# Semaphore naming for the output stores, and the wait at the end of the kernel

A Trainium2 kernel in Tile, reviewed for correctness before it was run.

## The reference

~~~python
import numpy as np
def setup_inputs():
    batch, seq, hidden, n_heads = (16, 512, 768, 12)
    head_dim = hidden // n_heads
    return {'x': np.random.randn(batch, seq, hidden).astype(np.float32), 'weight': np.random.randn(hidden, hidden).astype(np.float32), 'cos': np.random.randn(seq, head_dim).astype(np.float32), 'sin': np.random.randn(seq, head_dim).astype(np.float32), 'n_heads': n_heads}
def reference(x: np.ndarray, weight: np.ndarray, cos: np.ndarray, sin: np.ndarray, n_heads: int) -> np.ndarray:
    batch, seq, hidden = x.shape
    head_dim = hidden // n_heads
    y = np.matmul(x, weight)
    y = y.reshape(batch, seq, n_heads, head_dim)
    y1, y2 = (y[..., :head_dim // 2].copy(), y[..., head_dim // 2:].copy())
    cos_exp = cos[np.newaxis, :, np.newaxis, :].copy()
    sin_exp = sin[np.newaxis, :, np.newaxis, :].copy()
    cos1, cos2 = (cos_exp[..., :head_dim // 2].copy(), cos_exp[..., head_dim // 2:].copy())
    sin1, sin2 = (sin_exp[..., :head_dim // 2].copy(), sin_exp[..., head_dim // 2:].copy())
    out1 = y1 * cos1 - y2 * sin1
    out2 = y2 * cos2 + y1 * sin2
    out = np.concatenate([out1, out2], axis=-1)
    return out.reshape(batch, seq, hidden).astype(np.float32)
import numpy as _np_drawn
_drawn = setup_inputs
def setup_inputs():
    _np_drawn.random.seed(54217700)
    return _drawn()
~~~

## The kernel before

This version passed the check below.

~~~python
from contextlib import ExitStack
import numpy as np
import concourse.bass as bass
import concourse.tile as tile
from concourse import mybir
from concourse.bass import ds, ts
from concourse._compat import with_exitstack
FP32 = mybir.dt.float32
FP16 = mybir.dt.float16
MULT = mybir.AluOpType.mult
ADD = mybir.AluOpType.add
class Flow:
    def __init__(self, nc, tc):
        self.nc, self.tc = nc, tc
        self.eng = {
            "pe": nc.tensor, "dve": nc.vector, "act": nc.scalar,
            "pool": nc.gpsimd, "sp": nc.sync,
        }
        self.sems, self.count, self.known = {}, {}, {}
        self.wrote, self.readby = {}, {}
        self.seen = {e: {} for e in self.eng}
    def sem(self, name):
        if name not in self.sems:
            self.sems[name] = self.tc.alloc_semaphore("f_" + name)
            self.count[name] = 0
        return self.sems[name]
    def do(self, e, make, reads=(), writes=(), dma=None, tick=True, after=0):
        need = {}
        for k in reads:
            for s, v in self.wrote.get(k, {}).items():
                need[s] = max(need.get(s, 0), v)
        for k in writes:
            for d in (self.wrote, self.readby):
                for s, v in d.get(k, {}).items():
                    need[s] = max(need.get(s, 0), v)
        if e == "pe":
            need.pop("pe", None)
            if after:
                need["pe"] = after
        waits = self.settle(e, need)
        for s, v in waits[:-1]:
            self.eng[e].wait_ge(self.sem(s), v)
        i = make(self.eng[e])
        if waits:
            s, v = waits[-1]
            i.wait_op(self.sem(s), v, "sem-ge")
        name, step = (dma, 16) if dma else (e, 1)
        self.sem(name)
        at = self.count[name] + step
        if tick or dma:
            i.then_inc(self.sems[name], step)
            self.count[name] = at
            self.known[name, at] = dict(self.seen[e])
        for k in reads:
            d = self.readby.setdefault(k, {})
            d[name] = max(d.get(name, 0), at)
        for k in writes:
            self.wrote[k] = {name: at}
            self.readby[k] = {}
        return i
    def settle(self, e, need):
        seen = self.seen[e]
        left = [(s, v) for s, v in need.items() if seen.get(s, 0) < v]
        out = []
        for s, v in left:
            if any(
                (t, u) != (s, v) and self.known.get((t, u), {}).get(s, 0) >= v
                for t, u in left
            ):
                continue
            out.append((s, v))
        for s, v in left:
            seen[s] = max(seen.get(s, 0), v)
            for t, u in self.known.get((s, v), {}).items():
                seen[t] = max(seen.get(t, 0), u)
        return out
    def finish(self, e, keys):
        need = {}
        for k in keys:
            for d in (self.wrote, self.readby):
                for s, v in d.get(k, {}).items():
                    need[s] = max(need.get(s, 0), v)
        for s, v in self.settle(e, need):
            self.eng[e].wait_ge(self.sem(s), v)
@with_exitstack
def kernel_body(
    ctx: ExitStack,
    tc: tile.TileContext,
    x: bass.AP,
    weight: bass.AP,
    cos: bass.AP,
    sin: bass.AP,
    n_heads: int,
    out: bass.AP,
):
    ctx.enter_context(tc.tile_critical(no_gpsimd_drain=True))
    nc = tc.nc
    f = Flow(nc, tc)
    do = f.do
    P = nc.NUM_PARTITIONS
    B, S, H = x.shape
    NH = int(n_heads)
    D = H // NH
    HD = D // 2
    R = 32
    NQ = P // R
    NT = H // (2 * P)
    SB = S // P
    QB = 4
    NG = B * SB // QB
    NTILE = QB * NG
    CHUNKS = [(t, e) for t in range(NT) for e in range(2)]
    LAST = NG - 1
    BLOCKS = {}
    for g in range(5, 15):
        BLOCKS[g, 1] = "pool" if g % 2 == 0 and g >= 4 else "sp"
    def sbuf(name, shape, dt):
        return nc.alloc_sbuf_tensor(name, shape, dt).ap()
    NX, NB, NBH, NC, NCP, NXT, NXP, NOV = 10, 3, 3, 5, 2, 8, 4, 5
    ident = sbuf("ident", [P, P], FP16)
    csn = sbuf("csn", [P, 2, SB, D], FP32)
    w_raw = sbuf("w_raw", [P, NT, 2, H], FP32)
    w_sb = sbuf("w_sb", [P, NT, 2, H], FP16)
    xs_b = [sbuf(f"xs{i}", [P, H], FP32) for i in range(NX)]
    xb_b = [sbuf(f"xb{i}", [P, 2 * H], FP32) for i in range(NB)]
    xh_b = [sbuf(f"xh{i}", [P, 2 * H], FP16) for i in range(NBH)]
    xc_b = [sbuf(f"xc{i}", [P, H], FP16) for i in range(NC)]
    xd_b = [sbuf(f"xd{i}", [P, 2 * H], FP16) for i in range(NCP)]
    xt_b = [sbuf(f"xt{i}", [P, NT, 2, P], FP16) for i in range(NXT)]
    xp_b = [sbuf(f"xp{i}", [P, 2 * H], FP16) for i in range(NXP)]
    tq_mem = sbuf("tq", [P, 6144], FP32)
    cold = tq_mem[:, 0:256].bitcast(FP16)
    sin_sb = tq_mem[:, 6144 - SB * D : 6144].rearrange("p (r d) -> p r d", d=D)
    w_flat = w_raw.rearrange("p t e n -> p (t e n)")
    W_HOME = [f"wr{t}{h}" for t, h in CHUNKS]
    def products(at, n, lo, hi):
        mem, base, name = (tq_mem, at, "tq") if at < 6144 else (w_flat, at - 6144, "tw")
        keys = {f"{name}{c // 256}" for j in range(2)
                for c in range(base + j * n + lo, base + j * n + hi, 256)}
        v = mem[:, base : base + 2 * n].rearrange("p (j n) -> p j n", j=2)
        return v[:, :, lo:hi], sorted(keys)
    HOMES0, HOMES, HOMESL = (0, 1024, 3072, 4096), (6144, 0, 3072), (0, 1024, 2048, 3072, 4096, 5120)
    ov_b = [sbuf(f"ov{i}", [P, QB * H], FP32) for i in range(NOV)]
    py = nc.alloc_psum_tensor("py", [P, 6 * 512], FP32).ap()
    pt2 = nc.alloc_psum_tensor("pt", [P, 2, 512], FP32).ap()
    pt_b = [pt2[:, i] for i in range(2)]
    HP = P // 2
    def ring(name, n, state={}):
        k = state.get((id(f), name), 0)
        state[id(f), name] = k + 1
        return k % n
    def copy(e, o, i_):
        return lambda eng: (
            eng.copy(out=o, in_=i_) if e == "act" else eng.tensor_copy(out=o, in_=i_)
        )
    def where(i):
        g, s = divmod(i, QB)
        return QB * (g // SB) + s, g % SB
    def pair_of(i):
        return i // QB, (i % QB) // 2
    def is_block(i):
        return pair_of(i) in BLOCKS
    xs, xc, xT = {}, {}, {}
    def load(i, e="sp"):
        b, r = where(i)
        k = ring("xs", NX)
        xs[i] = k
        do(e, lambda eng: eng.dma_start(
            out=xs_b[k], in_=x[b].rearrange("(p r) h -> r p h", r=SB)[r]),
            writes=[f"xs{k}"], dma=f"xs{k}")
    def load_quarter(gh, q):
        g, h = gh
        b, r = where(g * QB + 2 * h)
        e = BLOCKS[gh]
        src = x[b : b + 2].rearrange("b (j a r) (q k) -> r q a (b j) k", r=SB, a=R, q=NQ)
        if q == 0:
            xs[gh] = ring("xh", NBH) if e == "pool" else ring("xb", NB)
        k = xs[gh]
        name = f"xh{k}" if e == "pool" else f"xb{k}"
        buf = xh_b[k] if e == "pool" else xb_b[k]
        dst = buf.rearrange("p (j k) -> p j k", j=2 * NQ)
        do(e, lambda eng: eng.dma_start(out=dst[ts(q, R)], in_=src[r, q]),
           writes=[f"{name}q{q}"], dma=name)
    wv = weight.rearrange("(p t e) n -> t e p n", t=NT, e=2)
    def load_w(c, e="sp"):
        t, h = c
        do(e, lambda eng: eng.dma_start(out=w_raw[:, t, h], in_=wv[t, h]),
           writes=[f"wr{t}{h}"], dma=f"w{t}{h}")
    def cast_w(c, e):
        t, h = c
        do(e, copy(e, w_sb[:, t, h], w_raw[:, t, h]),
           reads=[f"wr{t}{h}"], writes=[f"w{t}{h}"])
    def cast(i, e):
        k = xs[i]
        c = ring("xc", NC)
        xc[i] = c
        do(e, copy(e, xc_b[c].rearrange("p (t m e) -> p t m e", t=NT, e=2),
                   xs_b[k].rearrange("p (m t e) -> p t m e", t=NT, e=2)),
           reads=[f"xs{k}"], writes=[f"xc{c}"])
    def turn(i, e):
        c = xc[i]
        k = ring("pt", 2)
        z = ring("xt", NXT)
        src = xc_b[c].rearrange("p (t m e) -> p t e m", t=NT, e=2)
        pt = pt_b[k].bitcast(FP16)[:, 0:H].rearrange("p (t e m) -> p t e m", t=NT, e=2)
        for t, h in CHUNKS:
            do("pe", lambda eng: eng.transpose(pt[:, t, h, :], src[:, t, h, :], ident),
               reads=[f"xc{c}", "ident"], writes=[f"pt{k}"], tick=(t, h) == CHUNKS[-1])
        do(e, copy(e, xt_b[z], pt), reads=[f"pt{k}"], writes=[f"xt{z}"])
        xT[i] = (lambda t, h: xt_b[z][:, t, h, :], f"xt{z}")
    def turn_rows(i, e):
        c = xc[i]
        z = ring("xt", NXT)
        src = xc_b[c].rearrange("p (t m e) -> p t e m", t=NT, e=2)
        pts = [pt_b[r].bitcast(FP16)[:, 0 : H // 2].rearrange(
            "p (t e m) -> p t e m", t=NT, e=2) for r in range(2)]
        for t, h in CHUNKS:
            for r in range(2):
                rows = ts(r, HP)
                do("pe", lambda eng: eng.transpose(
                    pts[r][:, t, h, :], src[rows, t, h, :], ident[rows, rows]),
                    reads=[f"xc{c}", "ident"], writes=[f"pt{r}"], tick=(t, h) == CHUNKS[-1])
        do(e, copy(e, xt_b[z].rearrange("p t e (r m) -> p r (t e) m", r=2),
                   pt2.bitcast(FP16)[:, :, 0 : H // 2].rearrange("p r (c m) -> p r c m", m=HP)),
           reads=["pt0", "pt1"], writes=[f"xt{z}"])
        xT[i] = (lambda t, h: xt_b[z][:, t, h, :], f"xt{z}")
    def cast_pair(gh, e="act"):
        k = xs[gh]
        c = ring("xd", NCP)
        xc[gh] = c
        do(e, copy(e, xd_b[c].rearrange("p (t j e) -> p t j e", t=NT, e=2),
                   xb_b[k].rearrange("p (j t e) -> p t j e", t=NT, e=2)),
           reads=[f"xb{k}q{q}" for q in range(NQ)], writes=[f"xd{c}"])
    def turn_pair(gh):
        g, h = gh
        z = ring("xp", NXP)
        dst = xp_b[z].bitcast(FP32)
        if BLOCKS[gh] == "pool":
            k = xs[gh]
            src = xh_b[k].bitcast(FP32).rearrange("p (j t) -> p t j", t=NT)
            rd = [f"xh{k}q{q}" for q in range(NQ)]
        else:
            c = xc[gh]
            src, rd = xd_b[c].bitcast(FP32), [f"xd{c}"]
        v = xp_b[z].rearrange("p (t m e) -> p t e m", t=NT, e=2)
        do("dve", lambda eng: eng.transpose(out=dst, in_=src), reads=rd, writes=[f"xp{z}"])
        for s in (0, 1):
            xT[g * QB + 2 * h + s] = (
                lambda t, e, s=s: v[:, t, e, ts(s, P)], f"xp{z}")
    def units(g):
        if g < LAST:
            cut = [2560] if g == LAST - 1 else []
            at = [0, 512, 1536, 2048] + cut + [3072]
            return [(c, z, py[:, c:z], [f"ps{b}" for b in range(c // 512, z // 512)],
                     "dve" if (g, c) == (LAST - 1, 2560) else "pool")
                    for c, z in zip(at, at[1:])]
        u = [(c, c + 512, py[:, c : c + 512], [f"ps{c // 512}"], "pool")
             for c in range(0, 2048, 512)]
        if g == LAST:
            for k, (home, bank) in enumerate([
                (py[:, 2048:2304], "ps4"), (py[:, 2560:2816], "ps5"),
                (pt_b[0][:, 0:256], "pt0"), (pt_b[1][:, 0:256], "pt1"),
            ]):
                c = 2048 + 256 * k
                u.append((c, c + 256, home, [bank], "pool" if k < 3 else "dve"))
        return u
    def pieces(g, s):
        out_, lo = [], s * H
        for c0, c1, ps, banks, _ in units(g):
            step = 512 if len(banks) > 1 else c1 - c0
            for k, b in enumerate(banks):
                a, z = max(lo, c0 + k * step), min(lo + H, c0 + (k + 1) * step)
                if a < z:
                    out_.append((a, z, ps[:, a - c0 : z - c0], b))
        return out_
    def mm_piece(i, piece, c, start, stop, tick):
        g, s = divmod(i, QB)
        a, z, ps, bank = piece
        get, key = xT[i]
        t, h = c
        do("pe", lambda eng: eng.matmul(
            ps, get(t, h), w_sb[:, t, h, a - s * H : z - s * H], start=start, stop=stop),
            reads=[key, f"w{t}{h}"], writes=[bank], tick=tick)
    LAG = 1024
    closed = {}
    def walk(pair, r):
        g, h = divmod(pair, 2)
        for bank in ((0, 1, 2) if r == 0 else (2, 0, 1)):
            opens = (r == 0) == (bank < 2)
            lo = h * 1536 + bank * 512
            parts = [(lo, lo + 512)] if bank != 1 else [(lo, lo + 256), (lo + 256, lo + 512)]
            for a, z in parts:
                i = g * QB + a // H
                for c in CHUNKS:
                    yield z - a, (g, i, a, z, r, c, opens,
                                  opens and (a, c) == (lo, CHUNKS[0]),
                                  c == CHUNKS[-1], z == lo + 512)
    def one(g, i, a, z, r, c, opens, start, ends, whole):
        s, rows, (t, h), bank = i % QB, ts(r, HP), c, a // 512
        get, key = xT[i]
        after = closed[g, bank] if not opens and c == CHUNKS[0] else 0
        do("pe", lambda eng: eng.matmul(
            py[:, a:z], get(t, h)[rows], w_sb[rows, t, h, a - s * H : z - s * H],
            start=start, stop=not opens and ends and whole, skip_group_check=True),
            reads=[key, f"w{t}{h}"], writes=[f"ps{bank}"], tick=ends, after=after)
        if ends and whole and opens:
            closed[g, bank] = f.count["pe"]
        if ends and whole and not opens:
            ready.setdefault(g, set()).add(bank)
    ready, roped = {}, set()
    lines = [[], []]
    at = [0, LAG]
    def both(upto):
        while True:
            n = [(at[r], r) for r in (0, 1) if lines[r]]
            if not n or min(n)[0] >= upto:
                return
            r = min(n)[1]
            cols, what = lines[r].pop(0)
            at[r] += cols
            one(*what)
            g = what[0]
            for u in units(g):
                k = g, u[0]
                if k not in roped and {b for b in range(u[0] // 512, u[1] // 512)} <= ready.get(g, set()):
                    roped.add(k)
                    rope(g, u)
    ov_of = {}
    late, between, tq_of = [], [], [0]
    def rope(g, u):
        c0, c1, ps, banks, adder = u
        w, r = c1 - c0, g % SB
        nh = w // D
        whole = 0 < g < LAST - 1 and (g, c0 // 1536) != (LAST - 2, 1)
        if adder == "dve" and g == LAST:
            k = len(late)
            tq, keys = xs_b[k][:, 0 : 2 * w].rearrange("p (j n) -> p j n", j=2), [f"xs{k}"]
        elif 0 < g < LAST:
            lo = c0 % 1536
            if lo == 0:
                tq_of[0] = HOMES[ring("tq", len(HOMES))]
            tq, keys = products(tq_of[0], 1536, lo, lo + w)
            if tq_of[0] >= 6144:
                keys = keys + W_HOME
        else:
            homes = HOMESL if g else HOMES0
            tq, keys = products(homes[ring(f"tq{g}", len(homes))], w, 0, w)
        do("dve", lambda eng: eng.tensor_tensor(
            out=tq.rearrange("p j (h d) -> p j h d", d=D),
            in0=ps.rearrange("p (h d) -> p h d", d=D)
            .unsqueeze(1).broadcast_to((P, 2, nh, D)),
            in1=csn[:, :, r, :].unsqueeze(2).broadcast_to((P, 2, nh, D)),
            op=MULT), reads=banks + ["csn"], writes=keys)
        if g not in ov_of:
            ov_of[g] = ring("ov", NOV)
        o = ov_of[g]
        if whole:
            if c0 % 1536 == 0:
                return
            c0, w = c0 - 512, 1536
            tq, keys = products(tq_of[0], 1536, 0, 1536)
        def add():
            do(adder, lambda eng: eng.tensor_tensor(
                out=ov_b[o][:, ds(c0, w)].rearrange("p (h t d) -> p h t d", t=2, d=HD),
                in0=tq[:, 0].rearrange("p (h t d) -> p h t d", t=2, d=HD),
                in1=tq[:, 1].rearrange("p (h t d) -> p h t d", t=2, d=HD)[:, :, ::-1, :],
                op=ADD), reads=[q for q in keys if q not in W_HOME], writes=[f"ov{o}c{c}" for c in range(c0, c1, 64)])
        if adder == "dve":
            (late if g == LAST else between).append(add)
        else:
            add()
        if g == LAST and c0 == 0:
            for more in between:
                more()
    def store(g, c0, c1, e):
        o = ov_of[g]
        b, r = where(g * QB)
        s0, s1 = c0 // H, -(-c1 // H)
        dst = out.rearrange("b (p r) h -> r p b h", r=SB)[r, :, b + s0 : b + s1]
        src = ov_b[o].rearrange("p (b h) -> p b h", b=QB)[:, s0:s1]
        if (c1 - c0) % H:
            dst = dst[:, 0, c0 - s0 * H : c1 - s0 * H]
            src = src[:, 0, c0 - s0 * H : c1 - s0 * H]
        do(e, lambda eng: eng.dma_start(out=dst, in_=src),
           reads=[f"ov{o}c{c}" for c in range(c0, c1, 64)], dma=f"ov{o}_{c0}")
    do("dve", lambda eng: eng.memset(cold, 0.0), writes=["tq0"])
    do("pool", lambda eng: eng.memset(ident, 0.0), writes=["ident"])
    do("pool", lambda eng: eng.affine_select(
        out=ident, in_=ident, compare_op=mybir.AluOpType.not_equal, fill=1.0,
        base=0, pattern=[[-1, P]], channel_multiplier=1), writes=["ident"])
    order = [0, 1, "w0", 2, "w1", "w2", 3, "w3", "w4", "w5"]
    for k in order:
        if isinstance(k, int):
            load(k)
        else:
            load_w(CHUNKS[int(k[1])])
    do("sp", lambda eng: eng.dma_start(
        out=csn[:, 0], in_=cos.rearrange("(p r) d -> p r d", r=SB)), writes=["cos"], dma="cos")
    do("sp", lambda eng: eng.dma_start(
        out=sin_sb, in_=sin.rearrange("(p r) d -> p r d", r=SB)), writes=["tq23"], dma="sin")
    fetch, quarters = [], []
    soon = [p for p in sorted(BLOCKS) if BLOCKS[p] == "sp"]
    for i in range(QB, NTILE):
        if soon and i >= max(2, soon[0][0] - 1) * QB:
            quarters += [(soon[0], q) for q in (0, 2, 1, 3)]
            soon.pop(0)
        if not is_block(i):
            fetch.append(i)
            if quarters:
                fetch.append(quarters.pop(0))
        elif quarters and quarters[0][0] == pair_of(i):
            fetch.append(quarters.pop(0))
    fetched = [0]
    xs_used, xb_used = [0], [0]
    xs_sent, xb_sent = [4], [0]
    def pump():
        while fetched[0] < len(fetch):
            j = fetch[fetched[0]]
            if isinstance(j, int):
                if xs_sent[0] - xs_used[0] >= NX:
                    return
                load(j)
                xs_sent[0] += 1
            else:
                if j[1] == 0:
                    if xb_sent[0] - xb_used[0] >= NB:
                        return
                    xb_sent[0] += 1
                load_quarter(*j)
            fetched[0] += 1
    WARM = 12
    warmed = [0]
    def warm(k):
        for _ in range(k):
            b = warmed[0] % 6
            do("pe", lambda eng: eng.matmul(
                py[:, ts(b, 512)], cold[:, 0:P], cold, start=True, stop=warmed[0] < WARM - 6),
                reads=["tq0"], writes=[f"ps{b}"], tick=False)
            warmed[0] += 1
    def mm0(i, c):
        last = c == CHUNKS[-1]
        ps = pieces(0, i)
        for p in ps:
            a, z, _, bank = p
            stop = last and (z % 512 == 0)
            mm_piece(i, p, c, False, stop, tick=last or p is ps[-1])
    def castx(i, e):
        cast(i, e)
        xs_used[0] += 1
    U0 = units(0)
    warm(9)
    castx(0, "act")
    turn(0, "dve")
    castx(1, "act")
    warm(3)
    turn(1, "dve")
    castx(2, "act")
    cast_w(CHUNKS[0], "dve")
    for i in (0, 1):
        mm0(i, CHUNKS[0])
    turn(2, "act")
    castx(3, "act")
    for c in CHUNKS[1:3]:
        cast_w(c, "dve")
        for i in (0, 1):
            mm0(i, c)
    for c in CHUNKS[:2]:
        mm0(2, c)
    turn(3, "act")
    mm0(2, CHUNKS[2])
    for c in CHUNKS[3:5]:
        cast_w(c, "dve")
        for i in (0, 1, 2):
            mm0(i, c)
    cast_w(CHUNKS[5], "dve")
    do("dve", lambda eng: eng.tensor_copy(
        out=csn[:, 1, :, 0:HD], in_=sin_sb[:, :, HD:D]), reads=["tq23"], writes=["csn1"])
    do("dve", lambda eng: eng.tensor_scalar_mul(
        out=csn[:, 1, :, HD:D], in0=sin_sb[:, :, 0:HD], scalar1=-1.0),
        reads=["tq23", "csn1", "cos"], writes=["csn"])
    assert not quarters
    pump()
    rows_on = [False]
    state = {"cast": 4, "turn": 4, "bturn": 0, "pool": 0}
    pairs = sorted(BLOCKS)
    pool_pairs = [p for p in pairs if BLOCKS[p] == "pool"]
    def casts(upto, most=NTILE):
        while state["cast"] < min(upto, NTILE) and most > 0:
            most -= 1
            i = state["cast"]
            state["cast"] += 1
            if not is_block(i):
                castx(i, "act")
            elif i % 2 == 0 and BLOCKS[pair_of(i)] == "sp":
                cast_pair(pair_of(i))
                xb_used[0] += 1
            pump()
    def turns(upto, most=NTILE):
        while state["turn"] < min(upto, NTILE) and most > 0:
            i = state["turn"]
            state["turn"] += 1
            if not is_block(i):
                most -= 1
                (turn_rows if rows_on[0] else turn)(i, "act")
    def bturns(upto):
        while state["bturn"] < len(pairs):
            gh = pairs[state["bturn"]]
            if gh[0] * QB + 2 * gh[1] >= upto:
                return
            turn_pair(gh)
            state["bturn"] += 1
    def pool_loads(upto):
        while state["pool"] < len(pool_pairs):
            gh = pool_pairs[state["pool"]]
            if gh[0] * QB + 2 * gh[1] >= upto:
                return
            for q in (0, 2, 1, 3):
                load_quarter(gh, q)
            state["pool"] += 1
    stores = {}
    for g in range(LAST):
        for s in range(QB) if g < LAST - 5 else (0, 2):
            if g < LAST - 5:
                i, n = 3 * QB + QB * g + s, 1
            elif g < LAST - 1:
                i, n = QB * (LAST - 3) + 3 + 2 * (g - LAST + 5) + s // 2, 2
            else:
                i, n = QB * (g + 1) + s, 2
            stores.setdefault(i, []).append(
                (g, s * H, (s + n) * H, "act" if g < LAST - 2 else "sp"))
    C_AHEAD, T_AHEAD, B_AHEAD, P_AHEAD = 5, 3, 4, 20
    ROWS = QB * LAST - 2
    for i in (0, 1):
        mm0(i, CHUNKS[5])
    rope(0, U0[0])
    rope(0, U0[1])
    mm0(2, CHUNKS[5])
    rope(0, U0[2])
    casts(6)
    for c in CHUNKS[:3]:
        mm0(3, c)
    turns(5)
    for c in CHUNKS[3:5]:
        mm0(3, c)
    turns(6)
    mm0(3, CHUNKS[5])
    rope(0, U0[3])
    casts(8)
    for i in range(QB, NTILE):
        g, s = divmod(i, QB)
        us = units(g)
        done_to = (s + 1) * H
        rows_on[0] = QB <= i <= QB * LAST
        if i < ROWS:
            if s % 2 == 0:
                for r in range(2):
                    lines[r].extend(walk(i // 2, r))
            for n in range(1, 4):
                both((i - QB) * 4608 + n * 1536)
                if n == (1 if i > QB else 2):
                    turns(i + T_AHEAD, 1)
        if i == ROWS:
            both(NTILE * 4608)
        for n, p in enumerate(pieces(g, s)) if i >= ROWS else ():
            a, z, _, bank = p
            if n == 1 and i < QB * LAST:
                turns(i + T_AHEAD, 1)
            for c in CHUNKS:
                mm_piece(i, p, c, c == CHUNKS[0], c == CHUNKS[-1],
                         tick=c == CHUNKS[-1])
            for u in us:
                if u[1] == z:
                    rope(g, u)
        bturns(i + B_AHEAD)
        turns(i + 1 + (T_AHEAD if i > QB else 2), 1)
        for q in stores.get(i, ()):
            store(*q)
        casts(i + 1 + (C_AHEAD if i > QB else 4), 1 + i % 2)
        pool_loads(i + P_AHEAD)
        if g == LAST:
            if s == 2:
                store(g, 0, H, "sp")
            if s == 3:
                store(g, H, 2 * H, "act")
    nc.gpsimd.drain()
    store(LAST, 2 * H, 2048, "sp")
    store(LAST, 2048, 3 * H, "act")
    store(LAST, 3 * H, 3 * H + 256, "sp")
    store(LAST, 3 * H + 256, 3 * H + 512, "act")
    for add in late:
        add()
    store(LAST, 3 * H + 512, 4 * H, "sp")
    f.finish("sp", [f"ov{o}c{c}" for o in range(NOV) for c in range(0, QB * H, 64)])
_INS = ['x', 'weight', 'cos', 'sin', 'n_heads']
_OUTS = [((16, 512, 768), 'float32')]
_NUMBERS = {'n_heads': 12}
def kernel(**inputs):
    import numpy as _np
    import concourse.bacc as _bacc
    import concourse.tile as _tile
    from concourse import mybir as _mybir
    from concourse.bass_utils import run_bass_kernel_spmd as _run
    nc = _bacc.Bacc("TRN2", target_bir_lowering=False, num_devices=1)
    arrays, args = {}, []
    for name in _INS:
        if name in _NUMBERS:
            args.append(_NUMBERS[name])
            continue
        a = _np.ascontiguousarray(inputs[name])
        if a.dtype.kind in "iu":
            a = a.astype(_np.int64)
        arrays[f"in_{name}_dram"] = a
        args.append(nc.dram_tensor(f"in_{name}_dram", a.shape, _mybir.dt.from_np(a.dtype), kind="ExternalInput").ap())
    for i, (shape, dtype) in enumerate(_OUTS):
        dt = _mybir.dt.from_np(_np.dtype(dtype))
        args.append(nc.dram_tensor(f"out_{i}_dram", shape, dt, kind="ExternalOutput").ap())
    with _tile.TileContext(nc) as tc:
        kernel_body(tc, *args)
    r = _run(nc, [arrays], core_ids=[0])
    got = tuple(r.results[0][f"out_{i}_dram"] for i in range(len(_OUTS)))
    return got[0]
~~~

## The change

The change reduces the number of semaphores that the output stores use. All stores from one half of an `ov` buffer now count on one shared semaphore instead of one per starting column. The closing wait moves from the sync queue to the scalar queue, and its waits are sorted by when each semaphore was last used, so that the wait expected to finish last is placed last. Arithmetic, buffers and the order of issue stay as they were.

~~~diff
--- before.py
+++ after.py
@@ -15,9 +15,9 @@
         self.eng = {
             "pe": nc.tensor, "dve": nc.vector, "act": nc.scalar,
             "pool": nc.gpsimd, "sp": nc.sync,
         }
-        self.sems, self.count, self.known = {}, {}, {}
+        self.sems, self.count, self.known, self.order = {}, {}, {}, {}
         self.wrote, self.readby = {}, {}
         self.seen = {e: {} for e in self.eng}
     def sem(self, name):
         if name not in self.sems:
@@ -45,8 +45,9 @@
             s, v = waits[-1]
             i.wait_op(self.sem(s), v, "sem-ge")
         name, step = (dma, 16) if dma else (e, 1)
         self.sem(name)
+        self.order[name] = len(self.order) + sum(self.count.values())
         at = self.count[name] + step
         if tick or dma:
             i.then_inc(self.sems[name], step)
             self.count[name] = at
@@ -79,9 +80,9 @@
         for k in keys:
             for d in (self.wrote, self.readby):
                 for s, v in d.get(k, {}).items():
                     need[s] = max(need.get(s, 0), v)
-        for s, v in self.settle(e, need):
+        for s, v in sorted(self.settle(e, need), key=lambda q: self.order[q[0]]):
             self.eng[e].wait_ge(self.sem(s), v)
 @with_exitstack
 def kernel_body(
     ctx: ExitStack,
@@ -381,9 +382,9 @@
         if (c1 - c0) % H:
             dst = dst[:, 0, c0 - s0 * H : c1 - s0 * H]
             src = src[:, 0, c0 - s0 * H : c1 - s0 * H]
         do(e, lambda eng: eng.dma_start(out=dst, in_=src),
-           reads=[f"ov{o}c{c}" for c in range(c0, c1, 64)], dma=f"ov{o}_{c0}")
+           reads=[f"ov{o}c{c}" for c in range(c0, c1, 64)], dma=f"ov{o}_{c0 // (2 * H)}")
     do("dve", lambda eng: eng.memset(cold, 0.0), writes=["tq0"])
     do("pool", lambda eng: eng.memset(ident, 0.0), writes=["ident"])
     do("pool", lambda eng: eng.affine_select(
         out=ident, in_=ident, compare_op=mybir.AluOpType.not_equal, fill=1.0,
@@ -589,9 +590,9 @@
     store(LAST, 3 * H + 256, 3 * H + 512, "act")
     for add in late:
         add()
     store(LAST, 3 * H + 512, 4 * H, "sp")
-    f.finish("sp", [f"ov{o}c{c}" for o in range(NOV) for c in range(0, QB * H, 64)])
+    f.finish("act", [f"ov{o}c{c}" for o in range(NOV) for c in range(0, QB * H, 64)])
 _INS = ['x', 'weight', 'cos', 'sin', 'n_heads']
 _OUTS = [((16, 512, 768), 'float32')]
 _NUMBERS = {'n_heads': 12}
 def kernel(**inputs):
~~~

## The check

The check is the build for the chip, then a run in the instruction-level simulator with its race detector on. The run must end, and the outputs must be finite and agree with the reference within bounds. The ways it can end:

A. it passes
B. a data race: two accesses to the same memory (SBUF, PSUM or DRAM) that nothing orders, a PSUM bank conflict among them
C. a semaphore race: a wait that different increments can meet, or an increment or clear that is not ordered with a wait and can change what the wait sees
D. deadlock or hang: instructions wait on each other for ever, whether the build finds the cycle, the simulator stops, or the run times out
E. NaN or inf turns up in an output or on the way
F. wrong values: finite, but they differ from the reference by more than the check allows
G. a read of memory that was never written or still holds another tile's data, or an access out of bounds
H. the build refuses the kernel: no space, an operand or instruction that the hardware rules do not allow, or a check of the builder such as low-precision accumulation
I. the chip stops the program with an error

## The review, before the run

**What changed.** Only `store`, `finish` and a bookkeeping dictionary differ. Matmuls, PSUM banks, casts, transposes, shapes and numerics are those of the passing version.

**Bookkeeping.** `self.order[name]` is set on every `do`. Every name that `settle` can return has been through `do`, so the sort finds its key. Sorting ANDed waits changes no meaning. Safe.

**Finish on "act".** `need` takes the maximum over all `ov` keys, and no `ov` DMA waits on anything after `finish`. No cycle appears. The last group has o = 15 % 5 = 0.
- `ov0_0` goes 80 → 96 (sp) → 112 (act), and the wait is for 112.
- `ov0_1` goes 80 → 160 over five stores split between sp and act, and the wait is for 160.

Both are full totals, so every store must have landed. Safe.

**Semaphores shared by stores.** With H = 768, `c0 // (2 * H)` puts columns 0 and 768 on `ov{o}_0`, and 1536 and 2304 on `ov{o}_1`. Groups 0 to 9 issue four stores each from act. Two DMAs therefore share each semaphore, and nothing makes the second wait for the first. The Trainium skill's "DMA: Bandwidth & Descriptors" page says each DMA adds its 16 piecemeal as engines finish. It adds that two DMAs in flight on one semaphore make an intermediate value meaningless. Only a wait for the total of both is sound.

**Which waits ask for the total?** The waiters are the adds that rewrite an `ov` buffer five groups later.
- Groups 5 to 12 are `whole`. Each add writes 1536 columns, covers both stores and needs the larger count (32, then 64 where there are two visits of four stores). Safe.
- Group 15 follows group 10, which issued one store per half. It needs 80, a full total. Safe.
- Group 13's second half is excluded by `(g, c0 // 1536) != (LAST - 2, 1)`. It reuses ov3 after group 8. On `ov3_1`, group 3 left 16 and 32, and group 8's stores are recorded at 48 (columns 1536–2303) and 64 (2304–3071). The add for 1536–2048 touches only the first store's keys, so pool waits for `ov3_1 >= 48`.
- Group 14 is never `whole` and reuses ov4 after group 9. Its add for 0–512 waits for `ov4_0 >= 48`, and its add for 1536–2048 waits for `ov4_1 >= 48`. In both cases a second store raises the same semaphore to 64.

From a base of 32, 48 can be reached by ten increments from the first store and six from the second. The first store may then still be reading the columns that pool is about to overwrite.

**Does `settle` remove these waits?** Pool last learned 32 from this semaphore, at the group 8 or group 9 add. The other needs are counts of dve and pool. Neither engine has waited for `ov3_1`, `ov4_0` or `ov4_1` beyond 32, so `known` cannot imply 48 and the waits are emitted.

The old name `ov{o}_{c0}` gave each store of such a pair its own semaphore, so the needed value was always that store's total.

**Comparison with `load_quarter`.** That code also shares one semaphore among four DMAs. Its reader names all four quarters and so waits for the total. On reuse, the reader's own count implies that total, and `settle` drops the partial value. The new stores lack this protection.

**Timing.** Group 8's stores are issued at i = 46 and 47, and group 13 rewrites the buffer around i = 54. In simulated time both stores have probably landed, so values would come out right. A detector that reasons about ordering should still object to a wait that increments of either DMA can meet. The chief doubt is whether it treats stores on one queue as completing in order.

Least trusted: `dma=f"ov{o}_{c0 // (2 * H)}"` together with the non-`whole` adds of groups 13 and 14.

A 0.15, B 0.07, C 0.74, D 0.01, E 0.005, F 0.01, G 0.005, H 0.01, I 0.00

Forecast: C

## The result

The version failed with a semaphore race.

~~~text
SemaphoreRace: Pool (I-2186) waits for semaphore $135 f_ov3_1 >= 48, which can be met by Activation (I-1885) (incremented it to 48) and also by Activation (I-1914) (incremented it to 64): on hardware the wait may pass after either.
~~~

## The repair

A later version passed the same check. Against the failing version:

~~~diff
--- before.py
+++ after.py
@@ -383,7 +383,7 @@
             dst = dst[:, 0, c0 - s0 * H : c1 - s0 * H]
             src = src[:, 0, c0 - s0 * H : c1 - s0 * H]
         do(e, lambda eng: eng.dma_start(out=dst, in_=src),
-           reads=[f"ov{o}c{c}" for c in range(c0, c1, 64)], dma=f"ov{o}_{c0 // (2 * H)}")
+           reads=[f"ov{o}c{c}" for c in range(c0, c1, 64)], dma=f"ov{o}_{c0}")
     do("dve", lambda eng: eng.memset(cold, 0.0), writes=["tq0"])
     do("pool", lambda eng: eng.memset(ident, 0.0), writes=["ident"])
     do("pool", lambda eng: eng.affine_select(
~~~

## Why

**The fault.** The store's semaphore name became `dma=f"ov{o}_{c0 // (2 * H)}"`. With H = 768, the stores starting at columns 1536 and 2304 now both count on `ov{o}_1`. `do` still records for each store the count it would reach if the DMAs finished one after another.

**The arithmetic for `f_ov3_1`.** The buffer is chosen by `ring("ov", NOV)` with NOV = 5, so groups 3, 8 and 13 use ov3. Groups 3 and 8 satisfy `g < LAST - 5` (LAST = 15), so each issues four one-row stores from act:

- group 3, column 1536: recorded at 16
- group 3, column 2304: recorded at 32
- group 8, column 1536: recorded at 48, the I-1885 of the message
- group 8, column 2304: recorded at 64, the I-1914 of the message

Group 8's store at column 2304 depends on pool's add and on nothing from the store at column 1536. Both can be in flight on one semaphore.

**The wait.** Most groups add a whole half of 1536 columns at once. Such an add covers both stores and needs the larger count, which is the sum of all increments so far. Group 13's second half is excluded by `(g, c0 // 1536) != (LAST - 2, 1)`. Its first add writes columns 1536 to 2047 on pool, and the keys `ov3c1536` to `ov3c1984` were last read by group 8's store at column 1536. `readby` therefore asks for `ov3_1` at 48. This is the only add for which the code asks for 48 on that semaphore: group 13's next add, columns 2048 to 3071, also touches the second store's keys and needs 64. That makes it Pool's I-2186.

From 32, a value of 48 can be made of ten increments from the first store and six from the second. Reaching 48 thus does not show that the first store has finished reading the columns pool is about to overwrite.

**The repair.** Its one line restores `dma=f"ov{o}_{c0}"`. Group 8's store at column 1536 then counts on `ov3_1536`, which group 3 left at 16, and the wait is for 32. That is the total of everything issued on the semaphore before the add. Group 13's own store on that name comes after the add it must read. This cures the fault, because the awaited value now means that this store has landed.

**Not involved.** `self.order`, the sorted waits in `finish`, and `f.finish("act", ...)` all stay in the repaired version, which passed.

**Not settled.** The tool names one wait. Group 14 is never `whole` and reuses ov4 after group 9, so by the same count its adds at columns 0 and 1536 wait for 48 on `ov4_0` and `ov4_1` with 64 pending. No message shown confirms those. Whether any run would have produced wrong values is also not shown.

## On a chip

It could do harm: the Trainium skill's page "DMA: Bandwidth & Descriptors" says that two DMAs in flight on one semaphore can let a wait pass before the earlier one has fully landed, and that completion is not FIFO per issuing engine. Pool could then overwrite part of group 8's rows before a slow DMA engine had read them, and `out` could receive group 13's sums there. The code issues the two stores about eight trips of the main loop before the rewrite, so a hit would probably be rare; no chip run is shown.

## The review in hindsight

The review was right, down to the waiting engine, the semaphore and the two values: "so pool waits for `ov3_1 >= 48`". The deciding step was to ask which waits want a partial count rather than the total. That meant separating the `whole` adds from the non-`whole` adds of groups 13 and 14 and noticing that the first 512-column add covers only one of the two stores. It then checked that `settle` would not drop the wait, which the tool message bears out.

Its remaining doubt was whether stores on one queue count as completing in order. The tool answered that they do not: both increments in the message come from Activation. There is no real flaw in the reasoning.

## What to carry to other kernels

When a change merges DMA semaphores, list every wait on the merged one and compare its value with the sum of all increments that may have been issued on it by then; where the DMAs are not ordered with one another, a smaller value does not show which of them has landed. Look first at consumers that touch part of what the merged DMAs covered, such as tail iterations with smaller pieces, because the regular iterations may wait for the total by luck of their shape. Issuing both DMAs from one engine does not order their completion.
